# A change to a kernel

A Trainium2 kernel in Tile. Each change is traced through the code before it is run; then its result is given, and at the end why.

## The inputs

From the reference program:

~~~python
D_MODEL = 1024
BATCH = 1
SEQ = 512
DEPTH = 1
GM_WIDTH = D_MODEL // 2
GM_GROUPS = 8
GM_CHUNK = 128
DIL_PAIRS = ((128, 1), (512, 4), (2048, 16))
N_DIL = len(DIL_PAIRS)
HEADS_PER_GROUP = 8
HEAD_DIM = 64
ATT_WIDTH = HEADS_PER_GROUP * HEAD_DIM
N_ATT_HEADS = N_DIL * HEADS_PER_GROUP
ATT_BLOCK = 128
NEG_INF = -1e30
REL_BUCKETS = 32
REL_MAX_EXACT = 16
REL_MAX_DIST = 2048
N_EXPERTS = 32
TOP_K = 4
D_EXPERT = D_MODEL
SWIGLU_LIMIT = 7.0
SWIGLU_ALPHA = 1.702
MOE_BLOCK = 128
DN_ALPHA = (2 * DEPTH) ** 0.25
DN_BETA = (8 * DEPTH) ** -0.25
LN_EPS = 1e-5
UV_COLS = 2 * GM_WIDTH
QKV_COLS = N_DIL * 3 * ATT_WIDTH
GATE_COLS = 2 * D_MODEL
IN_COLS = UV_COLS + QKV_COLS + GATE_COLS
kernel_name = "hybrid_gmlp_dilated_attn_moe_deepnorm"
_first_inputs = setup_inputs
_narrow_inputs = setup_inputs
~~~

The reference program's inputs, by name, type and shape:

~~~text
x: float32 [1, 512, 1024]
c: float32 [1, 1024]
w_ada: float32 [1, 1024, 6144]
b_ada: float32 [1, 6144]
w_in: float32 [1, 1024, 7680]
gm_ln_g: float32 [1, 512]
gm_ln_b: float32 [1, 512]
gm_w_s: float32 [1, 8, 128, 128]
gm_b_s: float32 [1, 8, 128]
w_branch_a: float32 [1, 512, 1024]
w_branch_b: float32 [1, 512, 1024]
w_out: float32 [1, 1024, 1024]
rel_bias: float32 [32, 24]
ln1_g: float32 [1, 1024]
ln1_b: float32 [1, 1024]
w_router: float32 [1, 1024, 32]
b_router: float32 [1, 32]
w_gate: float32 [1, 32, 1024, 1024]
b_gate: float32 [1, 32, 1024]
w_up: float32 [1, 32, 1024, 1024]
b_up: float32 [1, 32, 1024]
w_down: float32 [1, 32, 1024, 1024]
b_down: float32 [1, 32, 1024]
ln2_g: float32 [1, 1024]
ln2_b: float32 [1, 1024]
~~~

## The kernel

This version passes the check below. Parts that the changes do not touch are left out, as marked.

~~~python
from collections import namedtuple
from contextlib import ExitStack, contextmanager
from functools import partial
import numpy as np
import concourse.bass as bass
import concourse.tile as tile
from concourse import mybir
F32 = mybir.dt.float32
F32R = mybir.dt.float32r
BF = mybir.dt.bfloat16
I32 = mybir.dt.int32
U32 = mybir.dt.uint32
AF = mybir.ActivationFunctionType
ALU = mybir.AluOpType
AX = mybir.AxisListType.X
ET = mybir.EngineType
# ... lines 17 to 22 stand in the diff
NE = 32
TOPK = 4
ALPHA = 2.0 ** 0.25
EPS = 1e-5
NEG = -1e30
LIMIT = 7.0
SEGS = (383, 255, 255)
SEG0 = (0, 383, 638)
OOB = 70000.0
NLAND = 9
def host_consts():
    cst = np.zeros((P, 3 * P + NE), np.float32)
# ... lines 35 to 41 stand in the diff
    oh = np.zeros((33, sum(SEGS)), np.float32)
    for g, n in enumerate(SEGS):
        for u in range(n):
            t = u - 127
            if g == 0:
                d = P - t if 0 <= t <= P else -1
            elif g == 1:
                d = -4 * t if t <= 0 else -1
            else:
                d = -4 * t if t <= 0 and t % 4 == 0 else -1
            if d < 0:
                oh[32, SEG0[g] + u] = NEG
            else:
                oh[bucket(d), SEG0[g] + u] = 1.0
    sel = np.concatenate([np.eye(NE, dtype=np.float32)] * 3, 0)
    return {"cst": cst, "ohb": oh, "sel": sel}
def layer(tc, I, out, dump=None, n_exp=NE):
    nc = tc.nc
    V, S, G, PE, SP = nc.vector, nc.scalar, nc.gpsimd, nc.tensor, nc.sync
    main = ExitStack()
    dram = main.enter_context(tc.tile_pool(name="dram", bufs=1, space=DRAM))
    cp = main.enter_context(tc.tile_pool(name="cp", bufs=1))
    land = main.enter_context(tc.tile_pool(name="land", bufs=4))
# ... lines 65 to 70 left out
    toep = [dram.tile([8, P, n], F32, name=f"toep{g}") for g, n in enumerate(SEGS)]
    cst = cp.tile([P, 2 * P], F32, name="cst_s")
    SP.dma_start(cst, I["cst"][:, :2 * P])
    ident = cst[:, :P]
    iota = cst[:, P:]
# ... lines 76 to 82 left out
    selb = cp.tile([96, NE], BF, name="selb")
    gidx = cp.tile([P, P], I32, name="gidx")
    wslot = cp.tile([P, P], F32, name="wslot")
    levw = cp.tile([1, 8], I32, name="levw")
# ... lines 87 to 89 left out
    def split_half(src, w, eng=V):
        hi = S.copy(w[:, 0], src)
        return hi, eng.tensor_tensor(w[:, 1], src, w[:, 0].bitcast(F32), op=ALU.subtract)
    def wload(ap, pool=None, eng=SP):
        t = (pool or land).tile([P, 2048], F32, name="land")
# ... lines 95 to 105 left out
    def rstd_of(dst, var, bias=epsT, scale=1.0):
        root = S.activation(dst, var, AF.Sqrt, bias=bias, scale=scale)
        V.reciprocal(dst, dst)
        return root
    @contextmanager
    def after(*ins):
        with ExitStack() as es:
            for i in ins:
                es.enter_context(tc.issue_after(i.ins))
            yield
    def ln_stats(small, src, tag, *eps):
        n = src.shape[-1] // 512
        st = small.tile([P, n, 6], F32, name=tag + "st", bufs=2)
        for i in range(n):
            V.bn_stats(st[:, i], src[:, 512 * i:512 * i + 512])
        mv = small.tile([P, 2], F32, name=tag + "mv", bufs=2)
        V.bn_aggr(mv, st)
# ... lines 123 to 125 left out
    def normalize(small, dst, src, mv, rs):
        nb = small.tile([P, 1], F32, name="nb", bufs=2)
        V.scalar_tensor_tensor(nb, mv[:, 0:1], -1.0, rs, op0=ALU.mult, op1=ALU.mult)
        S.activation(dst, src, AF.Identity, scale=rs, bias=nb)
    def hilo(dst_hi, dst_lo, src):
        return S.copy(dst_hi, src), V.tensor_tensor(dst_lo, src, dst_hi.bitcast(F32), op=ALU.subtract)
    def mm3(o, l, r, start, stop):
        PE.matmul(o, l[0], r[0], start=start, stop=False)
        PE.matmul(o, l[0], r[1], start=False, stop=False)
        return PE.matmul(o, l[1], r[0], start=False, stop=stop)
# ... lines 136 to 139 left out
    pA = fa.enter_context(tc.tile_pool(name="pA", bufs=1, space=PSUM))
# ... lines 141 to 146 left out
    def mmt():
        return pA.tile([P, 512], F32, name="mm", bufs=4)
    def att():
        return pA.tile([P, 512], F32, name="at", bufs=2)
    def ptt():
        return pA.tile([P, 4, P], F32, name="pt", bufs=1)
    def pot():
        return pA.tile([P, 512], F32, name="po", bufs=1)
    cs = f.tile([P, KT], F32, name="cs")
    SP.dma_start(cs, I["c"].rearrange("o (p k) -> (o p) k", p=P))
    ce = f.tile([P, KT], F32, name="ce")
    S.activation(ce, cs, AF.Exp, scale=-1.0)
    V.tensor_scalar(ce, ce, 1.0, None, op0=ALU.add)
    V.reciprocal(ce, ce)
    V.tensor_tensor(cs, cs, ce, op=ALU.mult)
    xs = b16(F32, 4, D)
    xv = I["x"].rearrange("(n p) f -> p n f", p=P)
    for n in range(4):
        SP.dma_start(xs[:, n], xv[:, n])
    bada = f.tile([48, P], F32, name="bada")
    SP.dma_start(bada, I["b_ada"].rearrange("o (a b) -> (o a) b", b=P))
    wav = I["w_ada"].rearrange("(p k) f -> p k f", p=P)
    def mod_acc(m):
        acc = q4()
        for a in range(4):
            t = wload(wav[:, 2 * a:2 * a + 2, m * D:(m + 1) * D])
            for k in range(2):
                kt = 2 * a + k
                src = t[:, D * k:D * k + D]
                if kt == 0:
                    V.tensor_scalar(acc, src, cs[:, 0:1], None, op0=ALU.mult)
                else:
                    V.scalar_tensor_tensor(acc, src, cs[:, kt:kt + 1], acc, op0=ALU.mult, op1=ALU.add)
        return acc
    st = f.tile([P, 4, 2, 6], F32, name="xst")
    mv = f.tile([P, 4, 2], F32, name="xmv")
    rs = f.tile([P, 4], F32, name="xrs")
    for n in range(4):
        for i in range(2):
            V.bn_stats(st[:, n, i], xs[:, n, 512 * i:512 * i + 512])
        V.bn_aggr(mv[:, n], st[:, n])
# ... lines 188 to 192 left out
    PE.transpose(pb[:, :48], bada, ident[:48, :48])
    S.copy(bcol, pb[:, :48])
    modc = f.tile([P, 2, KT], F32, name="modc")
    hh = b16(F32R, KT, T)
    hl = b16(F32R, KT, T)
    wiv = I["w_in"].rearrange("(kt p) f -> p kt f", p=P)
    early = []
    for hc in range(2):
        for m in (1, 0):
            acc = q4(F32, (512,))
            for a in range(2):
                t = wload(wav[:, 4 * a:4 * a + 4, m * D + 512 * hc:m * D + 512 * hc + 512])
                for k in range(4):
                    kt = 4 * a + k
                    src = t[:, 512 * k:512 * k + 512]
                    if kt == 0:
                        V.tensor_scalar(acc, src, cs[:, 0:1], None, op0=ALU.mult)
                    else:
                        V.scalar_tensor_tensor(acc, src, cs[:, kt:kt + 1], acc, op0=ALU.mult, op1=ALU.add)
            ps = att()
            for i in range(4):
                PE.matmul(ps[:, i:i + 1], acc[:, i * P:i * P + P], ones[:, 0:1], start=True, stop=True)
            c = slice(4 * hc, 4 * hc + 4)
            V.scalar_tensor_tensor(modc[:, m, c], ps[:, :4], float(m), bcol[:, m * KT + 4 * hc:m * KT + 4 * hc + 4],
                                   op0=ALU.add, op1=ALU.add)
        early += wsplit(wload(wiv[:, 4 * hc:4 * hc + 4, 512:1024]), halfA)
        for kt in range(4 * hc, 4 * hc + 4):
            pt = ptt() if kt % 2 else pA.tile([P, 4, P], F32, name="po", bufs=1)
            for n in range(4):
                PE.transpose(pt[:, n], xs[:, n, kt * P:kt * P + P], ident)
            hf = t2()
            S.activation(hf, pt.rearrange("p a b -> p (a b)"), AF.Identity, scale=modc[:, 1, kt:kt + 1],
                         bias=modc[:, 0, kt:kt + 1])
            hilo(hh[:, kt], hl[:, kt], hf)
# ... lines 227 to 231 left out
    def projT(c0, evac):
        ps = [mmt() for _ in range(4)]
        for hu, w in enumerate(chunk(wiv, c0)):
            for cb in range(4):
                for k in range(2):
                    kt = 2 * hu + k
                    s = slice(k * 512 + cb * P, k * 512 + cb * P + P)
                    mm3(ps[cb], (w[:, 0, s], w[:, 1, s]), (hh[:, kt], hl[:, kt]), kt == 0, kt == KT - 1)
                if hu == 3:
                    evac(cb, ps[cb])
    def projN(c0, step, evac, ws=None):
        ps = [mmt() for _ in range(4)]
        for hu, w in enumerate(ws or chunk(wiv, c0)):
            for b in range(4):
                tk = slice(b * P, b * P + P) if step == 1 else slice(b, T, 4)
                for k in range(2):
                    kt = 2 * hu + k
                    s = slice(k * 512, k * 512 + 512)
                    mm3(ps[b], (hh[:, kt, tk], hl[:, kt, tk]), (w[:, 0, s], w[:, 1, s]), kt == 0, kt == KT - 1)
# ... lines 251 to 253 left out
    def ev_gelu(dst):
        def ev(b, ps):
            dst[b] = t2()
            S.activation(dst[b], ps, AF.Gelu_apprx_tanh)
        return ev
    gln = q4(F32, (2, 512))
    SP.dma_start(gln[:, 0], I["gm_ln_g"].partition_broadcast(P))
    SP.dma_start(gln[:, 1], I["gm_ln_b"].partition_broadcast(P))
# ... lines 262 to 264 left out
    ohb = misc[:33, 3 * D:3 * D + sum(SEGS)]
    SP.dma_start(wsr, I["gm_w_s"].rearrange("g t s -> t g s"))
    bsr = f.tile([8, P], F32, name="bada")
    SP.dma_start(bsr, I["gm_b_s"])
    bsT = f.tile([P, 8], F32, name="bsT")
    pb = att()
    PE.transpose(pb[:, :8], bsr, ident[:8, :8])
    S.copy(bsT, pb[:, :8])
# ... lines 273 to 275 left out
    for h in range(2):
        pt = ptt()
        for i in range(4):
            PE.transpose(pt[:, i], wsr[:, 4 * h + i], ident)
        S.copy(wsT[:, 4 * h:4 * h + 4], pt)
# ... lines 281 to 295 left out
    for g in range(8):
        ps = pot()
        PE.matmul(ps[:, :256].rearrange("p (n c) -> p n c", n=4), wsT[:, g], vn[:, :, 64 * g:64 * g + 64],
# ... lines 299 to 306 left out
    SP.dma_start(relb[:32], I["rel_bias"])
    SP.dma_start(ohb, I["ohb"])
    for g in range(3):
        n = SEGS[g]
        ps = att()
        PE.matmul(ps[:8, :n], relb[:, 8 * g:8 * g + 8], ohb[:, SEG0[g]:SEG0[g] + n], start=True, stop=True)
        fv = f.tile([8, 512], F32, name="t2", bufs=22)
        S.copy(fv[:, :n], ps[:8, :n])
        G.dma_start(toep[g], fv[:, None, :n].to_broadcast([8, P, n]))
    def bias_tile(g, h0, nh, w):
        t = f.tile([P, nh, w], F32, name="bias", bufs=2)
        n = SEGS[g]
        SP.dma_start(t, bass.AP(tensor=toep[g].tensor, offset=toep[g].offset + h0 * P * n + 127,
# ... lines 320 to 322 left out
    for db in range(4):
        pt = ptt()
        for n in range(4):
            PE.transpose(pt[:, n], ya[n][:, db * P:db * P + P], ident)
        src = pt.rearrange("p n (i r) -> p n i r", r=4)
# ... lines 328 to 330 left out
        S.copy(ytmp.rearrange("p r (n i) -> p n i r", n=4), src)
        hilo(yaT[:, 0, db].rearrange("p (a b) -> p a b", a=4), yaT[:, 1, db].rearrange("p (a b) -> p a b", a=4), ytmp)
    def mod_row(m, i):
        acc = mod_acc(m)
        br = q4(F32, (D,), 1)
        SP.dma_start(br, I["b_ada"][:, m * D:m * D + D])
        for h in range(2):
            ps = att()
            PE.matmul(ps[0:1], ones[:, 0:1], acc[:, 512 * h:512 * h + 512], start=True, stop=True)
# ... lines 340 to 344 left out
    og = [[None] * 4 for _ in range(3)]
    def attention(g, between=()):
# ... lines 347 to 349 left out
        def ev_copy(dst, eng, perm):
            def ev(cb, ps):
                dst[cb] = t2()
                if perm:
                    o_, i_ = dst[cb].rearrange("p (r i) -> p i r", r=4), ps.rearrange("p (i r) -> p i r", r=4)
                else:
                    o_, i_ = dst[cb], ps
                if eng is S:
                    S.copy(o_, i_)
# ... lines 359 to 372 left out
        for j in range(8 // nh):
# ... lines 374 to 376 left out
            for b in range(4):
# ... lines 378 to 383 left out
                for i in range(nh):
                    h = h0 + 2 * i
                    r = slice(64 * (h % 2), 64 * (h % 2) + 64)
                    PE.matmul(sv[:, i], q[h // 2][r, b * P:b * P + P], k[h // 2][r, kc:kc + wv], start=True, stop=True)
# ... lines 388 to 391 left out
                V.tensor_reduce(mx, scv, op=ALU.max, axis=AX)
                nm = f.tile([P, 4], F32, name="nm", bufs=3)
                V.tensor_scalar(nm[:, :nh], mx, -1.0, None, op0=ALU.mult)
                for i in range(nh):
                    S.activation(scv[:, i], scv[:, i], AF.Exp, bias=nm[:, i:i + 1],
                                 accum_out=stats[g][:, b, 1, h0 + 2 * i:h0 + 2 * i + 1])
                nt = nh * nkb
                pt = ptt()
                for i in range(nt):
                    PE.transpose(pt[:, i], sc[:, i * P:i * P + P], ident)
                pT = f.tile([P, 4, P], F32, name="pT", bufs=2)
                V.tensor_copy(pT[:, :nt], pt[:, :nt])
                po = pot()
                for i in range(nh):
                    h = h0 + 2 * i
                    for kb in range(nkb):
                        vb = vv[b - 1 + kb0 + kb] if g == 0 else vv[b]
                        PE.matmul(po[:, 64 * i:64 * i + 64], pT[:, i * nkb + kb], vb[:, 64 * h:64 * h + 64],
                                  start=kb == 0, stop=kb == nkb - 1)
                S.copy(og[g][b].rearrange("p (h d) -> p h d", h=8)[:, hs],
# ... lines 412 to 418 left out
    for i, nm in enumerate(("b_gate", "b_up")):
        bA = q4(F32, (D,), 96)
        bB = f.tile([96, D], BF, name="t2", bufs=22)
        for q in range(3):
            SP.dma_start(bA[32 * q:32 * q + 32], I[nm])
        S.copy(bB, bA)
        for q in (1, 2):
            r = slice(32 * q, 32 * q + 32)
            for _ in range(q):
                V.tensor_tensor(bA[r], bA[r], bB[r], op=ALU.subtract)
                S.copy(bB[r], bA[r])
        G.dma_start(balld[:, i * D:i * D + D], bB)
    sels = f.tile([96, NE], F32, name="sels")
    SP.dma_start(sels, I["sel"])
# ... lines 433 to 435 left out
    def branch(name, yT, evac):
        view = I[name].rearrange("(kt p) f -> p kt f", p=P)
        for c in range(2):
            ps = [mmt() for _ in range(4)]
            for hu, w in enumerate(chunk(view, 512 * c, 1)):
                for cb in range(4):
                    for k in range(2):
                        kt = 2 * hu + k
                        s = slice(k * 512 + cb * P, k * 512 + cb * P + P)
                        mm3(ps[cb], (w[:, 0, s], w[:, 1, s]), (yT[:, 0, kt], yT[:, 1, kt]), kt == 0, kt == 3)
                    if hu == 1:
                        evac(4 * c + cb, ps[cb])
    def ev_brA(db, ps):
        S.copy(brA[:, db], ps)
    branch("w_branch_a", yaT, ev_brA)
    gt = [None] * 16
    def gates(c):
        def ev(cb, ps):
            t = t2()
            gt[4 * c + cb] = t
            S.copy(t.rearrange("p (r i) -> p i r", r=4), ps.rearrange("p (i r) -> p i r", r=4))
# ... lines 457 to 463 left out
    for r in range(4):
        SP.dma_start(o0p[r], o0q[:, r, :512])
    SP.dma_start(st0, o0q[:, :, 512:528])
# ... lines 467 to 485 left out
    for r in range(4):
# ... lines 487 to 491 left out
        pt = ptt()
        for db in range(4):
            PE.transpose(pt[:, db], og[0][r][:, db * P:db * P + P], ident)
        hilo(ybT[:, 0, :, r * P:r * P + P], ybT[:, 1, :, r * P:r * P + P], pt)
# ... lines 496 to 500 left out
        S.activation(gt[db], gt[db], AF.Sigmoid, scale=gone)
# ... lines 502 to 505 left out
        S.activation(gt[db], gt[db], AF.Sigmoid, scale=gone)
    mh = b16(F32R, 8, T)
    ml = b16(F32R, 8, T)
    def ev_brB(db, ps):
        t = gt[8 + db]
        V.tensor_tensor(t, ps, t, op=ALU.mult)
        (G if db < 5 else V).tensor_tensor(t, t, brA[:, db], op=ALU.add)
        hilo(mh[:, db], ml[:, db], t)
# ... lines 514 to 517 left out
    pB = fb.enter_context(tc.tile_pool(name="pB", bufs=1, space=PSUM, reuse_waits="tile"))
    def r4(name, bufs=2):
        return f.tile([P, D], F32, name=name, bufs=bufs)
    wov = I["w_out"].rearrange("(kt p) f -> p kt f", p=P)
# ... lines 522 to 529 left out
    xp = I["x"].rearrange("(i r) f -> i r f", r=4)
    rows, ts, hs = {}, [], [None] * 4
    def row(nm, src):
        rows[nm] = r4("row_" + nm, 1)
        SP.dma_start(rows[nm], src[0].partition_broadcast(P))
    row("g1", rowd[0:1])
    for r in range(4):
        ts.append(r4("lt", 3))
        SP.dma_start(ts[r], xp[:, r])
        if r == 1:
            row("ln1_g", I["ln1_g"])
            row("ln1_b", I["ln1_b"])
            S.activation(rows["ln1_b"], rows["ln1_b"], AF.Copy, scale=ALPHA)
    row("sc2", rowd[1:2])
    row("sh2", rowd[2:3])
    col2 = f.tile([P, 2, KT], F32, name="col2")
    for i in range(2):
        SP.dma_start(col2[:, i], rowd[1 + i].rearrange("(k p) -> p k", p=P))
    wr = f.tile([P, KT, NE], F32, name="wr")
    SP.dma_start(wr, I["w_router"].rearrange("(kt p) e -> p kt e", p=P))
    brt = f.tile([1, NE], F32, name="brt")
    SP.dma_start(brt, I["b_router"])
    pl = pB.tile([P, NE], F32, name="pl", bufs=1)
    for kt in range(KT):
        PE.matmul(pl[0:1], col2[:, 1, kt:kt + 1], wr[:, kt], start=kt == 0, stop=kt == KT - 1)
    V.tensor_tensor(brt, pl[0:1], brt, op=ALU.add)
    V.tensor_tensor(wr, wr, col2[:, 0, :, None].to_broadcast([P, KT, NE]), op=ALU.mult)
# ... lines 557 to 564 stand in the diff
    V.memset(oneb, 1.0)
    val = f.tile([P, 4], F32, name="val")
    G.iota(val, pattern=[[P, 4]], base=1, channel_multiplier=1,
           allow_small_or_imprecise_dtypes=True)
    eps = {}
    for tag, sc in (("l1", ALPHA ** -2), ("l2", ALPHA ** 2)):
        eps[tag] = f.tile([P, 1], F32, name=tag + "eps")
        G.memset(eps[tag], EPS * sc)
    sc = {"l1": ALPHA ** -2, "l2": 1.0}
    h2v = h2d.rearrange("(r p) f -> p r f", p=P)
    pcnt = pB.tile([P, NE], F32, name="pcnt", bufs=1)
    ptab = pB.tile([P, P], F32, name="ptab", bufs=1)
    ptabw = pB.tile([P, 2 * P], F32, name="ptabw", bufs=1)
    ends = f.tile([P, 3], F32, name="ends")
    for i in range(3):
        G.memset(ends[:, i:i + 1], float(P * (i + 1)))
    ohs = []
    def y_add(y, rows):
        G.indirect_dma_start(out=ysum, out_offset=bass.IndirectOffsetOnAxis(ap=rows, axis=0),
                             in_=y, in_offset=None, bounds_check=T - 1, oob_is_err=False, compute_op=ALU.add)
    def y_init(r, y, o):
        for n in range(2):
            s = slice(512 * n, 512 * n + 512)
            PE.matmul(o[n], bdn[:96, 1, P * r:P * r + P], bdn[:96, 0, s], start=True, stop=True)
            V.tensor_tensor(y[:, s], o[n], g2[:, s], op=ALU.mult)
        y_add(y, inorder[:, r:r + 1])
    def mix(r):
        t = ts[r]
        m = hs[r] = r4("h2", 4)
        ps = [pB.tile([P, 512], F32, name="mx", bufs=2) for _ in range(2)]
        def part(n, kts):
            s = slice(512 * n, 512 * n + 512)
            for kt in kts:
                mm3(ps[n], (mh[:, kt, r * P:r * P + P], ml[:, kt, r * P:r * P + P]),
                    (wo[kt][:, 0, s], wo[kt][:, 1, s]), kt == 0, kt == KT - 1)
        if r == 0:
            for kt in range(0, KT, 2):
                for n in range(2):
                    part(n, (kt, kt + 1))
        for n in range(2):
            if r:
                part(n, range(KT))
            s = slice(512 * n, 512 * n + 512)
            V.tensor_tensor(m[:, s], ps[n], rows["g1"][:, s], op=ALU.mult)
            V.scalar_tensor_tensor(t[:, s], t[:, s], ALPHA, m[:, s], op0=ALU.mult, op1=ALU.add)
    def row_stats(r, tag):
# ... lines 611 to 616 left out
        S.activation(hs[r], ts[r], AF.Identity, accum_out=sm[:, 0:1])
        S.activation(sm[:, 1:2], sm[:, 0:1], AF.Copy, scale=-1.0 / D)
        S.activation(hs[r], ts[r], AF.Square, bias=sm[:, 1:2], accum_out=sm[:, 2:3])
        root = S.activation(sm[:, 3:4], sm[:, 2:3], AF.Sqrt, scale=sc[tag] / D, bias=eps[tag])
# ... lines 621 to 623 left out
    def norms(r):
        t = ts[r]
        nm, rs, _ = row_stats(r, "l1")
        V.scalar_tensor_tensor(t, t, nm, rows["ln1_g"], op0=ALU.add, op1=ALU.mult)
        V.scalar_tensor_tensor(t, t, rs, rows["ln1_b"], op0=ALU.mult, op1=ALU.add)
        SP.dma_start(ysv[:, r], t)
# ... lines 630 to 633 left out
    def route(r):
        h = hs[r]
        hT = f.tile([P, KT, P], F32, name="h2T", bufs=1)
        for a in range(2):
            pt = pB.tile([P, 4, P], F32, name="pt2", bufs=2)
            for i in range(4):
                kt = 4 * a + i
                PE.transpose(pt[:, i], h[:, kt * P:kt * P + P], ident)
            (V.tensor_copy if a and r > 1 else S.copy)(hT[:, 4 * a:4 * a + 4], pt)
        G.tensor_tensor(h, h, rows["sc2"], op=ALU.mult)
        G.tensor_tensor(h, h, rows["sh2"], op=ALU.add)
        SP.dma_start(h2v[:, r], h)
        pl = pB.tile([P, NE], F32, name="pl", bufs=1)
        for kt in range(KT):
            PE.matmul(pl, hT[:, kt], wr[:, kt], start=kt == 0, stop=False)
        PE.matmul(pl, ones[0:1, :], brt, start=False, stop=True)
        lg = f.tile([P, NE], F32, name="lg", bufs=2)
# ... lines 651 to 659 left out
        oh = f.tile([P, TOPK, NE], F32, name="oh", bufs=2)
        V.tensor_tensor(oh, iota_e[:, None, :].to_broadcast([P, TOPK, NE]), ef[:, :, None].to_broadcast([P, TOPK, NE]),
                        op=ALU.is_equal)
        ohb_ = f.tile([P, NE], BF, name="ohbf", bufs=4)
        with nc.allow_low_precision("zeros and ones"):
            V.tensor_reduce(ohb_, oh.rearrange("p k e -> p e k"), op=ALU.add, axis=AX)
        ohs.append(ohb_)
        pp = pB.tile([P, NE], F32, name="pl", bufs=1)
        for i in range(r):
            PE.matmul(pp, oneb, ohs[i], start=i == 0, stop=False)
        PE.matmul(pp, trib, ohb_, start=r == 0, stop=True)
        PE.matmul(pcnt, oneb, ohb_, start=r == 0, stop=r == 3)
        pos = f.tile([P, TOPK], F32, name="pos", bufs=2)
        pj = f.tile([P, TOPK, NE], F32, name="pj", bufs=2)
        V.tensor_tensor(pj, oh, pp[:, None, :].to_broadcast([P, TOPK, NE]), op=ALU.mult)
        V.tensor_reduce(pos, pj, op=ALU.add, axis=AX)
# ... lines 676 to 679 left out
        V.tensor_reduce(bk[:, 0], bg, op=ALU.add, axis=AX)
# ... lines 681 to 690 left out
        for k in range(TOPK):
            PE.matmul(ptab, Av[:, k], C[:, k], start=r == 0 and k == 0, stop=r == 3 and k == TOPK - 1)
        def weights():
# ... lines 694 to 697 left out
            S.activation(tw, v8[:, :TOPK], AF.Exp, bias=nv, accum_out=td)
# ... lines 699 to 701 left out
            hilo(twh[:, 0], twh[:, 1], tw)
            wc = f.tile([P, TOPK, NE], F32, name="pj", bufs=2)
            V.tensor_tensor(wc, oh, tw[:, :, None].to_broadcast([P, TOPK, NE]), op=ALU.mult)
            ws = f.tile([P, NE], F32, name="lg", bufs=2)
            V.tensor_reduce(ws, wc.rearrange("p k e -> p e k"), op=ALU.add, axis=AX)
            w3 = f.tile([P, 3, NE], F32R, name="oh", bufs=2)
            hilo(w3[:, 0], w3[:, 2], ws)
            S.copy(w3[:, 1], w3[:, 0].bitcast(F32))
            pt = pB.tile([P, 4, P], F32, name="pt2", bufs=2)
            PE.transpose(pt[:96, 0], w3.bitcast(F32).rearrange("p a e -> p (a e)"), ident)
            S.copy(bdn[:96, 1, P * r:P * r + P], pt[:96, 0])
            W = f.tile([P, TOPK, 2, P], F32R, name="tW")
            for k in range(TOPK):
                for i in range(2):
                    last = S.activation(W[:, k, i], C[:, k].bitcast(F32), AF.Copy, scale=twh[:, i, k:k + 1].bitcast(F32))
                PE.matmul(ptabw, A[:, k], W[:, k].rearrange("p a b -> p (a b)"), start=r == 0 and k == 0,
# ... lines 718 to 729 left out
    landB = main.enter_context(tc.tile_pool(name="landB", bufs=NLAND - 4, reuse_waits="tile"))
    splB = main.enter_context(tc.tile_pool(name="splB", bufs=2, reuse_waits="tile"))
    gp = main.enter_context(tc.tile_pool(name="gp", bufs=1, reuse_waits="tile"))
    g2 = gp.tile([P, D], F32, name="g2")
    SP.dma_start(g2, rowd[3].partition_broadcast(P))
    yrow = gp.tile([P, D], F32, name="yrow")
    bdn = halfA(0)
    for q in range(3):
        SP.dma_start(xrow[32 * q:32 * q + 32], I["b_down"])
    S.copy(bdn[:96, 0], xrow[:96])
    G.tensor_tensor(bdn[32:64, 0], xrow[32:64], bdn[32:64, 0].bitcast(F32), op=ALU.subtract)
    norms(2)
    norm, root = norms(3)
    for w in wts[:2]:
        w()
    y_init(0, xrow, [pB.tile([P, 512], F32, name="mx", bufs=2) for _ in range(2)])
    wts.append(route(2))
    wts.append(route(3))
    tf = f.tile([P, P], F32, name="pj", bufs=2)
# ... lines 749 to 766 stand in the diff
    V.tensor_copy(wl, ptabw[:, :P])
    V.tensor_tensor(wslot, ptabw[:, P:], wl, op=ALU.add)
    if dump:
        dump("gidx", gidx)
        dump("wslot", wslot)
        dump("levw", levw)
        dump("h2", h2d)
    fb.close()
    early, late = (norm, root), (last_dve, last_act)
    moe(tc, nc, I, n_exp, main, xrow, land, splA, landB, splB, wload, split_half, hilo, mm3, h2d, ysum, actd, gidx, wslot, balld, selb, levw, ident, ysv, g2, yrow, y_init, y_add, inorder, out, epsT, after, early, late)
    main.close()
def moe(tc, nc, I, E, main, xrow, land, splA, landB, splB, wload, split_half, hilo, mm3, h2d, ysum, actd, gidx, wslot, balld, selb, levw, ident, ysv, g2, yrow, y_init, y_add, inorder, out, epsT, after, early, late):
    V, S, G, PE, SP = nc.vector, nc.scalar, nc.gpsimd, nc.tensor, nc.sync
    ms = ExitStack()
    sb = ms.enter_context(tc.tile_pool(name="moe", bufs=1, side="right", reuse_waits="tile"))
    splC = ms.enter_context(tc.tile_pool(name="splC", bufs=4, reuse_waits="tile"))
# ... lines 783 to 793 stand in the diff
        for h in range(2):
            for m in range(2):
                for a in range(2):
                    units.append((e, h, m, a))
        for a in range(4):
            units.append((e, 2, 2, a))
    L, W = {}, {}
    nsp = [0]
    def load(u, eng=SP):
        pool = land if u % NLAND < 4 else landB
        e, st, m, a = units[u]
        if m < 2:
            L[u] = wload(views[m][e, :, 4 * a:4 * a + 4, 512 * st:512 * st + 512], pool, eng)
        else:
            L[u] = wload(views[2][e, :, 2 * a:2 * a + 2, :], pool, eng)
    def do_split(u, eng=V, reload=True, halves=(0, 1)):
        if u >= len(units):
            return
        t = L[u]
        W.setdefault(u, [])
        for h in halves:
            i = nsp[0] % 10
            nsp[0] += 1
            pool = splA if i < 4 else splB if i < 6 else splC
            w = pool.tile([P, 2, D], F32R, name="splA" if i < 4 else "splB")
            ins = split_half(t[:, D * h:D * h + D], w, eng)
            W[u].append(w)
        if len(W[u]) == 2:
            L.pop(u)
            if reload and u + NLAND < len(units) - 4:
                load(u + NLAND)
            if u + NLAND >= len(units):
                fin.load(u + NLAND - len(units))
        return ins
    ball = sb.tile([96, 2 * D], BF, name="ball")
    xg = [sb.tile([P, D], F32, name=f"xg{i}") for i in range(2)]
    def gather(t, e, j, n=P):
        c = e * 4 + j
        G.indirect_dma_start(out=t[:n], out_offset=None, in_=h2d,
                             in_offset=bass.IndirectOffsetOnAxis(ap=gidx[:n, c:c + 1], axis=0),
# ... lines 834 to 929 stand in the diff
                    fin.spread("t")
                    fin.root("t")
# ... lines 932 to 943 stand in the diff
        load(u)
    with after(*early):
        for u in range(SA):
            do_split(u, G, reload=False)
    gather(xrow, 0, 0)
    G.dma_start(ball, balld)
    for u in range(SA):
        load(u + NLAND, G)
    for r, y in ((1, xg[0]), (2, xg[1]), (3, yrow)):
        y_init(r, y, [ptile() for _ in range(2)])
    with after(*late):
        do_split(SA)
    xT = sb.tile([P, 2, KT, P], F32R, name="xT")
    with after(*tr_split(xrow, KT, xT)):
        for u in range(SA + 1, SA + 4):
            do_split(u)
    if E > 1:
        gather(xrow, 1, 0)
    pend = []
    fin = None
    order = {}
    Last = namedtuple("Last", "ins")
    def queue(*fs):
        for f in fs:
            with after(*order.values()):
                ins = f()
            for i in ins if isinstance(ins, (tuple, list)) else (ins,):
                order[i.ins.engine] = i
    def ahead(u, *halves, eng=V):
# ... lines 973 to 981 stand in the diff
        pend.clear()
    class Finish:
        def __init__(self):
            self.t, self.x, self.tail = {}, {}, []
            c = slice(4 * NE - 4, 4 * NE)
            self.src, self.dst = (sb.tile([P, 4], I32, name=n) for n in ("fsrc", "fdst"))
            gf, gr = (sb.tile([P, 4], F32, name=n) for n in ("gf", "gr"))
            V.tensor_copy(gf, gidx[:, c])
            V.tensor_scalar(gr, gf, float(T - 1), None, op0=ALU.min)
            V.tensor_copy(self.src, gr)
            V.tensor_scalar(gr, gf, float(P), None, op0=ALU.is_ge)
            for i in (2, 3):
                V.scalar_tensor_tensor(gr, gf, float(P * i), gr, op0=ALU.is_ge, op1=ALU.add)
            V.tensor_scalar(gf, gf, 4.0, None, op0=ALU.mult)
            V.scalar_tensor_tensor(gf, gr, 1.0 - 4 * P, gf, op0=ALU.mult, op1=ALU.add)
            V.tensor_copy(self.dst, gf)
        def slot(self, n):
            n += len(units)
            t = (land if n % NLAND < 4 else landB).tile([P, 2, D], F32, name="land")
            return t[:, 0], t[:, 1]
        def late(self, k):
            return load(len(units) - 4 + k, SP if k else G)
        def line(self, *fs):
            for f in fs:
# ... lines 1006 to 1008 left out
                self.tail = [Last(i) for i in nc.cur_bb.bb.instructions[n:] if i.engine == ET.SP][-1:]
        def row(self, r):
            SP.dma_start(self.x[r], ysv[:, r])
        def load(self, k):
            if k == 0:
                self.ln_g, self.ln_b = self.slot(0)
                self.x[0] = xrow
                self.line(partial(self.row, 0), partial(SP.dma_start, self.ln_g, I["ln2_g"][0].partition_broadcast(P)),
                          partial(SP.dma_start, self.ln_b, I["ln2_b"][0].partition_broadcast(P)), partial(self.late, 1))
# ... lines 1018 to 1020 left out
            elif k == 2:
                self.x[3], self.x[4] = self.slot(2)
                self.line(partial(self.row, 3))
                order[ET.Pool] = self.fetch(0, self.x[4])
        def fetch(self, j, x):
            return G.indirect_dma_start(out=x, out_offset=None, in_=ysum,
                                 in_offset=bass.IndirectOffsetOnAxis(ap=self.src[:, j:j + 1], axis=0),
                                 bounds_check=T - 1, oob_is_err=False)
        def spread(self, r):
            st, x = sb.tile([P, 2, 6], F32, name="fst", bufs=2), self.x[r]
            mv, rs, nb = (sb.tile([P, n], F32, name=f"fm{i}", bufs=3) for i, n in enumerate((2, 1, 1)))
            for n in range(2):
                V.bn_stats(st[:, n], x[:, 512 * n:512 * n + 512])
            self.t[r] = rs, nb, mv
            return V.bn_aggr(mv, st)
        def root(self, r):
            rs, _, mv = self.t[r]
            return S.activation(rs, mv[:, 1:2], AF.Sqrt, bias=epsT)
# ... lines 1039 to 1042 left out
        def sums(self, r):
            x, sm = self.x[r], sb.tile([P, 4], F32, name="fsm", bufs=2)
            S.activation(self.free[:, 1], x, AF.Identity, accum_out=sm[:, 0:1])
            S.activation(sm[:, 1:2], sm[:, 0:1], AF.Copy, scale=-1.0 / D)
            S.activation(self.free[:, 1], x, AF.Square, bias=sm[:, 1:2], accum_out=sm[:, 2:3])
            self.t[r] = sm[:, 1:2], sm[:, 3:4]
            return S.activation(sm[:, 3:4], sm[:, 2:3], AF.Sqrt, scale=1.0 / D, bias=epsT)
# ... lines 1050 to 1052 left out
        def bias(self, r):
            nm, rs = self.t[r]
            self.t[r] = rs, nm
            return V.tensor_tensor(nm, nm, rs, op=ALU.mult)
        def norm(self, r):
            x = self.x[r]
            ins = S.activation(x, x, AF.Identity, scale=self.t[r][0], bias=self.t[r][1])
            G.tensor_tensor(x, x, self.ln_g, op=ALU.mult)
            ins = ins, G.tensor_tensor(x, x, self.ln_b, op=ALU.add)
            self.store(r)
            return ins
        def store(self, r):
            SP.dma_start(out.rearrange("(i r) f -> i r f", r=4)[:, r], self.x[r])
        def add(self, j, o, x, t):
            c = 4 * NE - 4 + j
            for n in range(2):
                s = slice(512 * n, 512 * n + 512)
                V.scalar_tensor_tensor(t[:, s], o[n], wslot[:, c:c + 1], g2[:, s], op0=ALU.mult, op1=ALU.mult)
                ins = V.tensor_tensor(t[:, s], t[:, s], x[:, s], op=ALU.add)
            self.x["t"] = t
            return ins
        def centre(self):
            t, (_, _, mv) = self.x["t"], self.t["t"]
            return V.scalar_tensor_tensor(t, t, mv[:, 0:1], self.ln_g, op0=ALU.subtract, op1=ALU.mult)
        def settle(self, j):
            t, (rs, _, _) = self.x["t"], self.t["t"]
            V.reciprocal(rs, rs)
            ins = V.scalar_tensor_tensor(t, t, rs, self.ln_b, op0=ALU.mult, op1=ALU.add)
            G.indirect_dma_start(out=out, out_offset=bass.IndirectOffsetOnAxis(ap=self.dst[:, j:j + 1], axis=0),
                                 in_=t, in_offset=None, bounds_check=T - 1, oob_is_err=False)
            return ins
        def shift(self, r):
            return V.scalar_tensor_tensor(self.x[r], self.x[r], self.t[r][0], self.ln_g, op0=ALU.add, op1=ALU.mult)
        def scale(self, r):
            ins = V.scalar_tensor_tensor(self.x[r], self.x[r], self.t[r][1], self.ln_b, op0=ALU.mult, op1=ALU.add)
            self.store(r)
            return ins
        def step(self, *fs):
            queue(*(partial(getattr(self, f), *a) for f, *a in fs))
        def stage(self, u0, aT, o):
# ... lines 1093 to 1096 left out
            end = d_unit(u0, aT, o)
            step(("spread", 1))
            ahead(u0 + 2, 0)
            step(("root", 1), ("factors", 1))
            with after(end):
                flush()
            ahead(u0 + 2, 1)
            d_unit(u0 + 1, aT, o)
            ahead(u0 + 3, 0)
            step(("norm", 1))
            ahead(u0 + 3, 1)
            d_unit(u0 + 2, aT, o)
            self.free = sb.tile([P, 2, KT, P], F32R, name="xT").bitcast(F32).rearrange("p a k b -> p a (k b)")
            step(("sums", 2), ("invert", 2), ("bias", 2), ("norm", 2), ("sums", 3))
            d_unit(u0 + 3, aT, o)
            step(("add", 0, o, self.x[4], yrow), ("spread", "t"), ("root", "t"), ("invert", 3), ("shift", 3), ("scale", 3), ("centre",), ("settle", 0))
    for e in range(E):
        lev, levP = field(words, e), field(wordsP, e)
        aT = sb.tile([P, 2, KT, P], F32R, name="aT")
# ... lines 1116 to 1132 stand in the diff
            if e == NE - 1 and st == 0:
                flush()
                fin.late(0)
            ahead(u0 + 1)
            gu_unit(u0, xT, pg)
            ahead(u0 + 2, 0)
            flush()
            ahead(u0 + 2, 1)
            gu_unit(u0 + 1, xT, pg)
            ahead(u0 + 3)
            queue(lambda: V.tensor_scalar(ga, pg, LIMIT, None, op0=ALU.min))
            ahead(u0 + 4, eng=G if e == NE - 1 and st else V)
            queue(lambda: S.activation(ga, ga, AF.Gelu_apprx_sigmoid))
            if e == NE - 1 and st:
                fin.step(("spread", 0), ("root", 0), ("factors", 0))
            bias(pu, e, 1, st)
            gu_unit(u0 + 2, xT, pu)
            gu_unit(u0 + 3, xT, pu)
            queue(lambda: V.tensor_scalar(pu, pu, LIMIT, -LIMIT, op0=ALU.min, op1=ALU.max),
                  lambda: V.scalar_tensor_tensor(ga, pu, 1.0, ga, op0=ALU.add, op1=ALU.mult))
            pend.append(lambda a=ga, st=st, aT=aT: tr_split(a, 4, aT[:, :, 4 * st:4 * st + 4]))
# ... lines 1154 to 1162 stand in the diff
        if e == NE - 1:
            fin.stage(u0, aT, o)
            further(e, 2, u0, lev, levP, fin)
            break
        ahead(u0 + 1)
        d_unit(u0, aT, o)
        ahead(u0 + 2, 0)
        flush()
        ahead(u0 + 2, 1)
        d_unit(u0 + 1, aT, o)
        ahead(u0 + 3)
        xT = sb.tile([P, 2, KT, P], F32R, name="xT")
        queue(lambda: tr_split(xrow, KT, xT))
        if e + 2 < E:
            used(e + 2, partial(gather, xrow, e + 2, 0))
        ahead(u0 + 4)
        d_unit(u0 + 2, aT, o)
        d_unit(u0 + 3, aT, o)
        pend.append(lambda e=e, o=o: y_out(e, 0, o, yrow))
        further(e, 2, u0, lev, levP)
# ... lines 1183 to 1194 left out
def kernel(**inputs):
# ... lines 1196 to 1199 left out
    for name in _INS:
        a = np.ascontiguousarray(inputs[name])
# ... lines 1202 to 1212 left out
~~~

## The check

Each version is built for the chip and then run in the instruction-level simulator with its race detector on. The run must end, and the outputs must be finite and agree with the reference within bounds. A version can fail by a data race, a semaphore race, a deadlock, NaN or inf, wrong values, a read of memory that it has not written, or a refusal by the build. The simulator fills memory that was never written with NaN and refuses most reads of bytes that still belong to an earlier tile. Tile gives a tile its slot at its first write; tiles of one tag take their slots in the order in which the code first writes them, while other ready work may be reordered; a deadlock over slots is found when the kernel is built. The race detector takes semaphore waits and drains, with what follows from them, as order. Queue order serves between TensorE's matmuls and transposes, except in the row-tile case below; on another engine it does not order a compute instruction's write after an earlier compute instruction's read, whatever the distance. It also counts as data races, when nothing orders them, two engines on one PSUM bank and 32-partition quadrant, reads included; two matmuls from different row tiles of one tiling mode into one bank and quadrant; and two Pool instructions in which different Q7 cores both read or both write the same 16 partitions, the cores being counted from each operand's start partition. A wait on an engine's compute instruction covers its earlier compute instructions. Most reads of SBUF or PSUM bytes last written under another tensor's name are refused, padding included.

## Change 1, to the kernel above

~~~diff
--- before.py
+++ after.py
@@ -17,6 +17,7 @@
 PSUM = bass.MemoryType.PSUM
 DRAM = bass.MemoryType.DRAM
 P = 128
+H = P // 2
 T = 512
 D = 1024
 KT = D // P
@@ -35,7 +36,7 @@
     cst[:, :P] = np.eye(P)
     cst[:, P:2 * P] = np.arange(P)
     cst[:, 2 * P:3 * P] = np.triu(np.ones((P, P)), 1)
-    cst[:, 3 * P:] = 4.0 ** (np.arange(NE) % 12)
+    cst[:, 3 * P:] = 8.0 ** (np.arange(NE) % 8)
     edges = np.array([16, 22, 30, 40, 54, 73, 99, 134, 182, 246, 332, 450, 609, 825, 1117, 1513])
     def bucket(d):
         return d if d < 16 else 15 + int((edges <= d).sum())
@@ -557,8 +558,8 @@
     trib = f.tile([P, P], BF, name="trib")
     tri = f.tile([P, P], F32, name="pj", bufs=2)
     SP.dma_start(tri, I["cst"][:, 2 * P:3 * P])
-    pow4 = f.tile([P, NE], F32, name="pow4")
-    SP.dma_start(pow4, I["cst"][:, 3 * P:])
+    pow8 = f.tile([P, NE], F32, name="pow8")
+    SP.dma_start(pow8, I["cst"][:, 3 * P:])
     iota_e = iota[:, :NE]
     V.tensor_copy(trib, tri)
     oneb = f.tile([P, P], BF, name="oneb")
@@ -749,18 +750,16 @@
     V.tensor_scalar(tf, ptab, 0.0, OOB, op0=ALU.is_equal, op1=ALU.mult)
     V.scalar_tensor_tensor(tf, ptab, -1.0, tf, op0=ALU.add, op1=ALU.add)
     last_dve = V.tensor_copy(gidx, tf)
-    lw = f.tile([1, 8], F32, name="lw")
-    V.memset(lw, 0.0)
-    for q, n in ((0, P), (3, 32)):
+    lw = f.tile([1, 2, 4], F32, name="lw")
+    for q, n in enumerate((64, 16)):
         lv = f.tile([1, 2, NE], F32, name="lv", bufs=2)
         V.tensor_scalar(lv[:, 0], pcnt[0:1], float(n), None, op0=ALU.is_gt)
-        for i in (2, 3):
+        for i in range(2, 8):
             V.tensor_scalar(lv[:, 1], pcnt[0:1], float(n * i), None, op0=ALU.is_gt)
             V.tensor_tensor(lv[:, 0], lv[:, 0], lv[:, 1], op=ALU.add)
-        V.tensor_tensor(lv[:, 0], lv[:, 0], pow4[0:1], op=ALU.mult)
-        for i in range(3):
-            V.tensor_reduce(lw[:, q + i:q + i + 1], lv[:, 0, 12 * i:min(12 * i + 12, NE)], op=ALU.add, axis=AX)
-    V.tensor_copy(levw, lw)
+        V.tensor_tensor(lv[:, 0], lv[:, 0], pow8[0:1], op=ALU.mult)
+        V.tensor_reduce(lw[:, q], lv[:, 0].rearrange("p (a b) -> p a b", b=8), op=ALU.add, axis=AX)
+    V.tensor_copy(levw, lw.rearrange("p a b -> p (a b)"))
     for w in wts[2:]:
         last_act = w()
     wl = f.tile([P, P], F32, name="oh", bufs=2)
@@ -783,11 +782,11 @@
     ps = ms.enter_context(tc.tile_pool(name="pM", bufs=1, space=PSUM, reuse_waits="tile"))
     def lev_words(engs, q=0):
         return [nc.values_load(levw[0:1, i:i + 1], engines=engs, min_val=0, max_val=(1 << 24) - 1,
-                               skip_runtime_bounds_check_because="a sum of twelve two-bit fields")
-                for i in range(q, q + 3)]
+                               skip_runtime_bounds_check_because="a sum of eight three-bit fields")
+                for i in range(q, q + 4)]
     words = lev_words([ET.PE, ET.Activation, ET.DVE, ET.Pool])
     wordsP = lev_words([ET.Pool])
-    wordsQ = lev_words([ET.Pool], 3)
+    wordsQ = lev_words([ET.Pool], 4)
     views = [I[n].rearrange("e (kt p) f -> e p kt f", p=P) for n in ("w_gate", "w_up", "w_down")]
     units = []
     for e in range(E):
@@ -834,96 +833,109 @@
                              bounds_check=T - 1, oob_is_err=False)
     def used(e, f):
         q = field(wordsQ, e)
-        with tc.If(q < 2, preferred_fallthrough_block=True) as two:
-            with tc.If(q < 1, preferred_fallthrough_block=True) as one:
-                f(32)
-            with one.Else():
-                f(64)
-        with two.Else():
-            with tc.If(q < 3, preferred_fallthrough_block=True) as three:
-                f(96)
-            with three.Else():
-                f(P)
+        def pick(lo, hi):
+            if hi - lo == 1:
+                return f(16 * hi)
+            mid = (lo + hi) // 2
+            with tc.If(q < mid, preferred_fallthrough_block=True) as c:
+                pick(lo, mid)
+            with c.Else():
+                pick(mid, hi)
+        pick(0, 8)
     def ptile():
         return ps.tile([P, 512], F32, name="mm", bufs=6)
     def pttile():
         return ps.tile([P, 4, P], F32, name="ptm", bufs=2)
-    def tr_split(src, n, dst, pts=None):
+    def tr_split(src, n, dst, pts=None, half=False):
         for b in range(0, n, 4):
             pt = pts[b // 4] if pts else pttile()
             for i in range(4):
                 PE.transpose(pt[:, i], src[:, (b + i) * P:(b + i) * P + P], ident)
-            ins = hilo(dst[:, 0, b:b + 4], dst[:, 1, b:b + 4], pt)
+            if half:
+                ins = hilo(dst[:, 0, b:b + 4, :H], dst[:, 0, b:b + 4, H:], pt[:, :, :H])
+            else:
+                ins = hilo(dst[:, 0, b:b + 4], dst[:, 1, b:b + 4], pt)
         return ins
-    def bias(o, e, m, h):
+    def bias(o, e, m, h, start=True):
         n = o.shape[0]
         PE.matmul(o, selb[:, e:e + 1].to_broadcast([96, n]), ball[:, m * D + h * 512:m * D + h * 512 + 512],
-                  start=True, stop=False)
-    def gu_unit(u, xT, o):
+                  start=start, stop=False)
+    def mm(o, x, kt, w, start, stop, half):
+        if half:
+            PE.matmul(o, x[:, 0, kt], w[0], start=start, stop=False)
+            return PE.matmul(o, x[:, 0, kt], w[1], start=False, stop=stop)
+        return mm3(o, (x[:, 0, kt], x[:, 1, kt]), w, start, stop)
+    def gu_unit(u, xT, o, half=False):
         e, st, m, a = units[u]
         for k in range(4):
             w = W[u][k // 2]
             c = slice((k % 2) * 512, (k % 2) * 512 + 512)
             kt = 4 * a + k
-            mm3(o, (xT[:, 0, kt], xT[:, 1, kt]), (w[:, 0, c], w[:, 1, c]), False, kt == KT - 1)
-    def d_unit(u, aT, o):
+            mm(o, xT, kt, (w[:, 0, c], w[:, 1, c]), half and kt == 0, kt == KT - 1, half)
+            if half and kt == 0:
+                bias(o[:H], e, m, st, False)
+    def d_unit(u, aT, o, half=False):
         e, st, m, a = units[u]
         for k in range(2):
             w = W[u][k]
             ft = 2 * a + k
             for n in range(2):
                 c = slice(n * 512, n * 512 + 512)
-                end = mm3(o[n], (aT[:, 0, ft], aT[:, 1, ft]), (w[:, 0, c], w[:, 1, c]), ft == 0, ft == KT - 1)
+                end = mm(o[n], aT, ft, (w[:, 0, c], w[:, 1, c]), ft == 0, ft == KT - 1, half)
         return end
     def tmp(name, bufs=1):
         return sb.tile([P, 512], F32, name=name, bufs=bufs)
-    def y_out(e, j, o, y):
+    def y_out(e, j, o, y, half=False):
         c = e * 4 + j
         for n in range(2):
             ins = S.activation(y[:, n * 512:n * 512 + 512], o[n], AF.Copy, scale=wslot[:, c:c + 1])
         G.tensor_tensor(y, y, g2, op=ALU.mult)
         if j:
-            y_add(y, gidx[:, c:c + 1])
+            n = H if half else P
+            y_add(y[:n], gidx[:n, c:c + 1])
         else:
             used(e, lambda n: y_add(y[:n], gidx[:n, c:c + 1]))
         return ins
     def field(ws, e):
-        return (ws[e // 12] >> (2 * (e % 12))) & 3
+        return (ws[e // 8] >> (3 * (e % 8))) & 7
     def further(e, st, u0, lev, levP, fin=None):
         X = {}
-        def body(j):
-            if j == 1:
-                X["o"] = [ptile() for _ in range(3)]
-                X["xe"] = sb.tile([P, 2, KT, P], F32R, name="xe")
-                if st < 2:
-                    X["gx"] = tmp("gx")
-                X["pt"] = [pttile(), pttile()]
+        def both(dst, o, t):
+            S.copy(t[H:], o[H:])
+            V.tensor_tensor(dst[:H], o[:H], t[H:], op=ALU.add)
+        def body(j, half):
             xe, act = X["xe"], actd[j - 1].rearrange("p (s f) -> p s f", s=2)
             rows = xg[(j - 1) % 2]
             if st == 2 and j == 3:
                 G.dma_start(rows, actd[2])
             o = [X["o"][(2 * j + n) % 3] for n in range(2)]
             if st < 2:
-                for n in range(2):
+                for n in range(0 if half else 2):
                     bias(o[n], e, n, st)
-            tr_split(rows, KT, xe, X["pt"])
+            tr_split(rows, KT, xe, X["pt"], half)
             if st < 2:
-                if j == 1:
-                    with tc.If(levP > 2, preferred_fallthrough_block=False):
+                if j == 1 and not half:
+                    with tc.If(levP > 5, preferred_fallthrough_block=False):
                         gather(rows, e, 3)
                 for q in range(2):
-                    gu_unit(u0 + q, xe, o[0])
+                    gu_unit(u0 + q, xe, o[0], half)
                 ac = X["gx"]
-                V.tensor_scalar(ac, o[0], LIMIT, None, op0=ALU.min)
+                if half:
+                    both(ac, o[0], ac)
+                V.tensor_scalar(ac, ac if half else o[0], LIMIT, None, op0=ALU.min)
                 S.activation(ac, ac, AF.Gelu_apprx_sigmoid)
                 for q in range(2, 4):
-                    gu_unit(u0 + q, xe, o[1])
+                    gu_unit(u0 + q, xe, o[1], half)
+                if half:
+                    both(o[1], o[1], ac)
                 V.tensor_scalar(o[1], o[1], LIMIT, -LIMIT, op0=ALU.min, op1=ALU.max)
                 V.scalar_tensor_tensor(ac, o[1], 1.0, ac, op0=ALU.add, op1=ALU.mult)
                 G.dma_start(act[:, st], ac)
             else:
                 for q in range(4):
-                    d_unit(u0 + q, xe, o)
+                    d_unit(u0 + q, xe, o, half)
+                for n in range(2 if half else 0):
+                    both(o[n], o[n], rows[:, 512 * n:512 * n + 512])
                 if fin:
                     fin.fetch(j, fin.free[:, 0])
                     fin.add(j, o, fin.free[:, 0], rows)
@@ -932,12 +944,21 @@
                     fin.centre()
                     fin.settle(j)
                 else:
-                    y_out(e, j, o, rows)
+                    y_out(e, j, o, rows, half)
         def nest(j):
-            with tc.If(lev > j - 1, preferred_fallthrough_block=False):
-                body(j)
-                if j < 3:
-                    nest(j + 1)
+            with tc.If(lev > 2 * j - 1, preferred_fallthrough_block=False):
+                if j == 1:
+                    X["o"] = [ptile() for _ in range(3)]
+                    X["xe"] = sb.tile([P, 2, KT, P], F32R, name="xe")
+                    if st < 2:
+                        X["gx"] = tmp("gx")
+                    X["pt"] = [pttile(), pttile()]
+                with tc.If(lev > 2 * j, preferred_fallthrough_block=True) as more:
+                    body(j, False)
+                    if j < 3:
+                        nest(j + 1)
+                with more.Else():
+                    body(j, True)
         nest(1)
     SA = 1
     for u in range(NLAND):
@@ -973,9 +994,9 @@
         if u < len(units) and len(W.get(u, ())) < 2:
             queue(lambda: do_split(u, eng, halves=halves or (0, 1)))
     def rows_ahead(e, levP):
-        with tc.If(levP > 0, preferred_fallthrough_block=False):
+        with tc.If(levP > 1, preferred_fallthrough_block=False):
             gather(xg[0], e, 1)
-            with tc.If(levP > 1, preferred_fallthrough_block=False):
+            with tc.If(levP > 3, preferred_fallthrough_block=False):
                 gather(xg[1], e, 2)
     def flush():
         queue(*pend)
@@ -1116,17 +1137,17 @@
         if e == 0:
             rows_ahead(0, levP)
         else:
-            with tc.If(field(wordsP, e - 1) > 0, preferred_fallthrough_block=False):
+            with tc.If(field(wordsP, e - 1) > 1, preferred_fallthrough_block=False):
                 rows_ahead(e, levP)
         if e + 1 < E:
-            with tc.If(levP < 1, preferred_fallthrough_block=False):
+            with tc.If(levP < 2, preferred_fallthrough_block=False):
                 rows_ahead(e + 1, field(wordsP, e + 1))
         if e == NE - 1:
             fin = Finish()
         for st in range(2):
             u0 = 12 * e + 4 * st
             if st == 1:
-                with tc.If(levP > 2, preferred_fallthrough_block=False):
+                with tc.If(levP > 5, preferred_fallthrough_block=False):
                     gather(xg[0], e, 1)
             pg, pu, ga = ptile(), ptile(), tmp("ga")
             bias(pg, e, 0, st)
@@ -1154,9 +1175,9 @@
             further(e, st, u0, lev, levP)
             for q in range(4):
                 W.pop(u0 + q)
-        with tc.If(levP > 0, preferred_fallthrough_block=False):
+        with tc.If(levP > 1, preferred_fallthrough_block=False):
             G.dma_start(xg[0], actd[0])
-            with tc.If(levP > 1, preferred_fallthrough_block=False):
+            with tc.If(levP > 3, preferred_fallthrough_block=False):
                 G.dma_start(xg[1], actd[1])
         u0 = 12 * e + 8
         o = [ptile(), ptile()]
~~~

### Trace

1. Hunks in order.
- `H = 64`.
- `cst` columns 384..415 become powers of 8.
- `pow4` becomes `pow8`, same size.
- `lw` becomes [1,2,4]. Its memset goes, thresholds become 64 and 16 with i up to 7, and there is one reduce per half.
- `lev_words` loads four words; `wordsQ` starts at 4.
- `used` becomes a binary tree over eight leaves.
- `tr_split`, `bias`, `gu_unit`, `d_unit` and `y_out` gain a half form. `mm` and `both` are new.
- `further` makes its tiles in `nest`, with body(j, False) and an Else with body(j, True).
- `levP` thresholds 0, 1, 2 become 1, 3, 5, and `< 1` becomes `< 2`.

2. Packed words. For n = 64, `lv[:, 0]` counts i = 1..7 with cnt > 64i. Then cnt = 64 gives 0, 129 gives 2, 449..512 gives 7. One word is at most 7·(8^8−1)/7 = 16777215 = 2^24−1, which equals `max_val`. Every partial sum is an integer below 2^24, so fp32 is exact. `field` reads word e//8 at shift 3·(e%8): e = 0 gives word 0, shift 0; e = 13 gives word 1, shift 15; e = 31 gives word 3, shift 21. That matches `pow8`.

3. Does removing `V.memset(lw, 0.0)` leave unwritten bytes? `lw[:, q]` is [1,4], and the reduce of [1,4,8] over X gives 4. With q = 0 and 1 all eight elements are written before `V.tensor_copy(levw, lw.rearrange(...))`. `levw` has eight entries, read as 0..3 and 4..7. No gap.

4. `used`. For n = 16, q = ceil(cnt/16)−1, capped at 7. pick(0,8) splits at 4, then 2 or 6, then 1, 3, 5 or 7; leaf lo calls f(16·hi). cnt = 1 gives 16 rows, 17 gives 32, 112 gives 112, 113 or more gives 128. Rows are never too few. Stale rows of `xrow` beyond n stay finite, and `y_add(y[:n], gidx[:n, ...])` never scatters them. Each Else directly follows its If.

5. Levels. Chunk j exists if cnt > 128j, meaning lev ≥ 2j: `lev > 2 * j - 1`. The full form needs cnt > 128j+64: `lev > 2 * j`. j = 1: 129..192 half, 193 and up full. j = 3: 385..448 half, 449..512 full. A further chunk implies the present one is full, so nesting `nest(j+1)` in the full branch loses nothing. For Pool, `> 1` is cnt > 128, `> 3` is > 256 and `> 5` is > 384, matching chunks 1, 2, 3. `levP < 2` is the complement of `> 1`. The gather of chunk 3 inside body 1 is skipped in the half form, where cnt ≤ 192.

6. Half arithmetic. `hilo(dst[:, 0, b:b+4, :H], dst[:, 0, b:b+4, H:], pt[:, :, :H])` puts hi in stationary columns 0..63 and lo in 64..127, shapes [128,4,64]. `mm` multiplies by w[0] and w[1]: rows 0..63 give hi·(w0+w1), rows 64..127 give lo·(w0+w1). Their sum is the product, lo·lo included. `x[:, 1]` is not read in this form, so it needs no write.

7. Does the late bias survive the written-bits? At kt = 0 the first matmul has start=True over 128 partitions and 512 columns; w[1] adds; then `bias(o[:H], e, m, st, False)` adds to rows 0..63, whose bits are set. `kt == 0` occurs in unit u0 (m = 0, o[0]) and u0+2 (m = 1, o[1]), once each. The Trainium skill's PSUM page has a non-first matmul accumulate where the bit is set, which is this case. Operands are [96,64] stationary and [96,512] moving, from row 0; no second row tile enters. The bias lands only in the hi half, so the sum holds it once.

8. `both(ac, o[0], ac)`. ScalarE writes ac[64:] from o[64:]; VectorE writes ac[:64] from PSUM o[:64] and SBUF ac[64:]. Is the operand mix legal? The Trainium skill's Vector engine page restricts two SBUF inputs in different quadrants; only one input here is in SBUF, and only one in PSUM. The SBUF input at 64, after a Vector instruction that read SBUF from partition 0, is a start-quadrant difference that page treats as a hold. The VectorE read of o follows the ScalarE read through the dependency on ac[64:]. Both halves of ac are then written before the full-width `tensor_scalar`.

9. `both(o[1], o[1], ac)`. ScalarE overwrites ac[64:], already used up; ac[:64] keeps the gelu. VectorE writes PSUM o[1][:64] in fp32, in place and elementwise. The following product is right in rows 0..63; rows 64..127 hold finite leftovers. They go to `act[:, st]`, and at st = 2 `tr_split` takes only columns :H of pt, which drops them.

10. Down stage. `d_unit` starts at ft = 0 for each n. `both(o[n], o[n], rows[:, ...])` overwrites rows[64:] after the transposes read them, an access that Tile tracks. `rows` is not needed again as input, since half is the last chunk. `y_out` reads all 128 rows of o, all written, and scatters `y[:64]` with `gidx[:64]`. For e = 31 `fin.add` scales rows 64..127 by zero slot weights, and unused slots have out-of-range destinations.

11. Tiles across branches. `X["o"]`, `xe`, `gx` and `pt` are made in the outer If and first written in the full branch at j = 1: o[2], o[0], then o[1] at j = 2. The half branch at j = 1 uses o[2], o[0], which it writes itself (start=True). At run time each branch writes before it reads. The tags `mm` (6) and `ptm` (2) get no more tiles than before. Is the slot wait of a first write inside one branch repeated in the Else? Tile's semaphores are its own charge; no printed line shows a missing wait. `fin.spread` in both branches takes new tiles of `fst` and `fm*`; each is last used in its own body.

12. Engines in the nest. `words` is loaded on PE, Activation, DVE and Pool, and the bodies issue only on these. `wordsP` conditions hold only Pool gathers and DMAs. Pool now holds 12 words instead of 9; whether the registers suffice cannot be formed from the printed lines. New SBUF growth is nil.

13. Weighing. No fault follows from the printed lines. The riskiest new access is VectorE reading o[:H] with t[H:] while the bank was just read by ScalarE; the line `S.copy(t[H:], o[H:])`, which must finish before t[H:] is read, closes it. Residual risk is in tiles shared between the two branches and in register count. The forecast is a pass.

Verdict before the run: it passes the check (chance of passing: 77 in 100).

### Result

The version passed the check.

## Why change 1 passed

A near version deadlocked:

~~~text
DeadlockException: Deadlock detected!
Tile splB_6384 (needed by I-6385, InstTensorCopy from kernel.py::92) is waiting for a slot of tag 'splB' (without tag= or offset=, a tile's tag is its name) of pool 'splC' (bufs=4); all of that tag's slots are held by splB_5264, splB_5267, splB_5750, splB_5753.
Tile mm_5931 (needed by I-5911, BassTileConditionalBlock from kernel.py::955) is waiting for a slot of tag 'mm' (without tag= or offset=, a tile's tag is its name) of pool 'pM' (bufs=6); only 2 of that tag's slots are held (by mm_5748, mm_5749), but this control-flow block can't start until as many are free as its body uses.
[cut]
~~~

From that version to this one:

~~~diff
--- before.py
+++ after.py
@@ -905,10 +905,4 @@
             V.tensor_tensor(dst[:H], o[:H], t[H:], op=ALU.add)
         def body(j, half):
-            if j == 1:
-                X["o"] = [ptile() for _ in range(3)]
-                X["xe"] = sb.tile([P, 2, KT, P], F32R, name="xe")
-                if st < 2:
-                    X["gx"] = tmp("gx")
-                X["pt"] = [pttile(), pttile()]
             xe, act = X["xe"], actd[j - 1].rearrange("p (s f) -> p s f", s=2)
             rows = xg[(j - 1) % 2]
@@ -954,4 +948,10 @@
         def nest(j):
             with tc.If(lev > 2 * j - 1, preferred_fallthrough_block=False):
+                if j == 1:
+                    X["o"] = [ptile() for _ in range(3)]
+                    X["xe"] = sb.tile([P, 2, KT, P], F32R, name="xe")
+                    if st < 2:
+                        X["gx"] = tmp("gx")
+                    X["pt"] = [pttile(), pttile()]
                 with tc.If(lev > 2 * j, preferred_fallthrough_block=True) as more:
                     body(j, False)
~~~

The riskiest place is slot demand, not arithmetic: `further` now has two alternative bodies at `j == 1`. In the passing version `nest` makes `X["o"] = [ptile() for _ in range(3)]` once, in the outer If, and both `body(1, False)` and `body(1, True)` take theirs from those three.

The near version made them inside `body`, so each call made its own three. The message gives the rule: a control-flow block cannot start until as many slots are free as its body uses. It reports `mm` with `bufs=6` and two slots held, so four were free. That suffices for three tiles but not for five, the demand if both branches count. The message prints no demand, so five is inferred from the code (the Else body at `j == 1` uses only two of its three), and the moved lines fit it.

The rest of the cycle is likely this, since the report is cut. The two held tiles are the `o` pair that the pended `y_out` still has to read. `queue` puts that `y_out` behind split copies through `after(*order.values())`. A split copy, the reported InstTensorCopy, waits for a slot of `splC`, whose four tiles are weights that the blocked block has yet to read. With three tiles shared, the block can start, read the weights and free those slots.

On a chip. No chip run of this version is shown, and a pass in the simulator leaves that open.

The trace in hindsight. The forecast was right. Step 11 decided it: the tiles "are made in the outer If" and "`mm` (6) and `ptm` (2) get no more tiles than before". It did not weigh this against slots already held when the block starts, and it treated the branch question mainly as one of semaphore waits. The result settles step 12's doubt about registers, for the build and simulator only, and step 11's doubt about the Else branch only as far as this run took that branch. Step 12's register count and step 11's trust in Tile's waits were left open, not derived.

To carry over. When a body is split into If and Else variants inside a Tile control-flow block, count the pool slots the whole block asks for against those still held by work queued behind it. Check whether shared tiles are made once outside the variants or once in each.
